# A change to a kernel

A Trainium2 kernel in raw Bass. Each change is traced through the code before it is run; then its result is given, and at the end why.

## The inputs

From the reference program:

~~~python
D_MODEL = 1024
BATCH = 1
SEQ = 512
DEPTH = 1
N_META = 16
BLOCK = 128
MLA_HEADS = 8
QK_NOPE = 64
QK_ROPE = 32
V_HEAD = 64
Q_LORA = 256
KV_LORA = 128
ROPE_THETA = 10000.0
MLA_WIDTH = MLA_HEADS * V_HEAD
CONV_CH = 512
CONV_K = 31
CONV_WIDTH = CONV_CH
MIX_WIDTH = MLA_WIDTH + CONV_WIDTH
IN_COLS = 2 * CONV_CH + Q_LORA + KV_LORA + QK_ROPE
N_KEYS = 128
N_EXPERTS = N_KEYS * N_KEYS
PEER_HEADS = 8
PEER_DK = 128
PEER_DK_HALF = PEER_DK // 2
PEER_TOPK = 16
PEER_CHUNK = 128
NORM_EPS = 1e-6
DEPTH_2 = 2
N_A_LAYERS = DEPTH_2 // 2
N_B_LAYERS = DEPTH_2 - N_A_LAYERS
CONV_WIDTH_2 = 3
FFN_HIDDEN = -(-8 * D_MODEL // (3 * 256)) * 256
N_HEADS = 16
N_KV_GROUPS = 4
HEADS_PER_GROUP = N_HEADS // N_KV_GROUPS
HEAD_DIM = 64
L_CMP = 32
D_CMP = 16
L_SLC = 64
N_SEL = 16
WINDOW = 512
CMP_HIDDEN = 256
Q_BLOCK = 64
N_KV_SETS = 6
RMS_EPS = 1e-5
NEG_INF = -1e30
FORCE_BONUS = 1e4
_drawn_inputs = setup_inputs
def setup_inputs(seed=0):
    out = dict(first_inputs(seed))
    for name, value in second_inputs(seed + 1).items():
        if name != "x":
            out[name + "_2"] = value
    return out
def setup_inputs(seed=0):
    import zlib
    import numpy as np
    out = dict(_drawn_inputs(seed))
    spreads = {}
    factors = {'g_q': 3.397,
     'b_conv_ln': 3.054,
     'g_out_attn': 3.25,
     'g_out_conv': 3.24,
     'g_ffn_norm': 7.147,
     'kv_norm_2': 8.0,
     'cmp_pe_k_2': 22.827,
     'cmp_pe_v_2': 60.604,
     'b_norm_2': 8.0,
     'f_norm_2': 3.506}
    for name, (base, spread) in spreads.items():
        noise = np.random.default_rng([zlib.crc32(name.encode()), seed]).standard_normal(out[name].shape)
        drawn = base * np.exp(spread * noise) if base else spread * noise
        out[name] = __import__('jax').numpy.asarray(drawn.astype(out[name].dtype))
    for name, factor in factors.items():
        out[name] = (out[name] * factor).astype(out[name].dtype)
    return out
~~~

## The kernel

This version passes the check below. Parts that the changes do not touch are left out, as marked.

~~~python
from contextlib import ExitStack
import numpy as np
import concourse.bass as bass
from concourse import mybir
F32 = mybir.dt.float32
F32R = mybir.dt.float32r
F16 = mybir.dt.float16
U32 = mybir.dt.uint32
ALU = mybir.AluOpType
ACT = mybir.ActivationFunctionType
AX = mybir.AxisListType.X
P = 128
# ... lines 13 to 15 left out
NMETA = 16
# ... lines 17 to 19 left out
ST = SEQ // P
# ... lines 21 to 30 left out
NK = 128
# ... lines 32 to 41 left out
HD = 64
# ... lines 43 to 61 left out
class Lined:
    def __init__(self, nc, ctx, prefix=""):
        self.nc, self.ctx, self.prefix, self.n = nc, ctx, prefix, 0
    def __call__(self, name, shape, dt=F32):
        made = self.ctx.enter_context(self.nc.sbuf_tensor(self.prefix + name, shape, dt))
        over = -(-self.nc.sbuf_base // 32) * 32 % LINE
        if over:
            self.n += 1
            self.ctx.enter_context(self.nc.sbuf_tensor(f"{self.prefix}fill{self.n}_{name}", [P, (LINE - over) // 4], F32))
        return made
class Count:
    def __init__(self, eng, sem):
        self.eng, self.sem, self.n = eng, sem, 0
# ... lines 75 to 77 left out
    def wait(self):
        self.eng.wait_ge(self.sem, self.n)
    def link(self, ins):
        self.step(ins)
        self.wait()
# ... lines 83 to 96 left out
        self.feed = Feed(nc, ctx, sb, weights(t))
# ... lines 98 to 104 left out
def weights(t):
    def gu(layer):
        return pieces(t["f_w_gu"][layer * 2 * FT * P:(layer + 1) * 2 * FT * P, :], 2 * FT, D)
    def down(layer):
        rows = pieces(t["f_w_down"][layer * DT * P:(layer + 1) * DT * P, :], DT, F)
        return [w[:, a * P:b * P] for w in rows for a, b in DOWN]
    front_tiles = {("ckv", 0): t["w_ckv"][:, :], ("krope", 0): t["w_krope"][:, :]}
    for name, where, n, cols in (("cq", "w_cq", 2, D), ("q", "w_uq", 4, 4 * P)):
        for c, w in enumerate(pieces(t[where], n, cols)):
            front_tiles[(name, c)] = w
    for c, w in enumerate(pieces(t["w_ab"], 2 * CT, D)):
        front_tiles[("ba"[c % 2], c // 2)] = w
    return [
        ("front", [front_tiles[key] for key in front_order()[0]]),
        ("peer", pieces(t["w_out"], DT, D) + pieces(t["peer_wq"], DT, D)
         + pieces(t["peer_uT"], NK, D) + pieces(t["peer_v"], NK, D)),
        ("short", pieces(t["a_w_in"], 3 * DT, D) + pieces(t["a_w_out"], DT, D)),
        ("ffn0", gu(0) + down(0)),
        ("nsain", pieces(t["w_kraw"], 8, D) + [t["w_v2"][:, i * D:(i + 1) * D] for i in range(DT // 2)]
         + pieces(t["w_q2"], DT - 1, D) + [t["w_gate2"][:, :], t["w_q2"][(DT - 1) * P:DT * P, :]]),
        ("nsaout", pieces(t["b_w_o"], DT, D)),
        ("ffn1", gu(1) + down(1)),
    ]
class Stage:
# ... lines 129 to 140 left out
    def sb(self, name, shape, dt=F32):
        return Lined(self.nc, self.ctx, f"{self.name}_")(name, shape, dt)
    def banks(self, n=8):
        return self.ctx.enter_context(self.nc.psum_tensor(f"{self.name}_psum", [P, n, 512], F32))
# ... lines 145 to 147 left out
class Feed:
    SLOTS = 3
    def __init__(self, nc, ctx, sb, parts):
        self.at = nc.sbuf_base
        self.buf = sb("w", [P, self.SLOTS, D])
        self.hi = sb("w_hi", [P, self.SLOTS, D], F32R)
        self.lo = sb("w_lo", [P, self.SLOTS, D], F32R)
        self.into = [ctx.enter_context(nc.semaphore(f"w_in{i}")) for i in range(self.SLOTS)]
        self.rounded = ctx.enter_context(nc.semaphore("w_rounded"))
        self.split = ctx.enter_context(nc.semaphore("w_split"))
        self.done = ctx.enter_context(nc.semaphore("w_done"))
        self.tiles, self.first, self.count = [], {}, {}
        for name, tiles in parts:
            self.first[name], self.count[name] = len(self.tiles), len(tiles)
            self.tiles += tiles
        self.n_loaded = self.n_rounded = self.n_split = 0
        self.splitter = None
    def load_to(self, sp, m):
        for n in range(self.n_loaded, min(m, len(self.tiles))):
            w = self.tiles[n]
            if n >= self.SLOTS:
                sp.wait_ge(self.split, n - self.SLOTS + 1)
            sp.dma_start(self.buf[:, n % self.SLOTS, 0:w.shape[1]], w).then_inc(self.into[n % self.SLOTS], 16)
        self.n_loaded = max(self.n_loaded, min(m, len(self.tiles)))
    def round_to(self, act, m):
        for n in range(self.n_rounded, min(m, len(self.tiles))):
            c, x = self.tiles[n].shape[1], n % self.SLOTS
            act.wait_ge(self.into[x], 16 * (n // self.SLOTS + 1))
            if n >= self.SLOTS:
                act.wait_ge(self.done, n - self.SLOTS + 1)
            act.activation(self.hi[:, x, 0:c], self.buf[:, x, 0:c], ACT.Copy).then_inc(self.rounded, 1)
        self.n_rounded = max(self.n_rounded, min(m, len(self.tiles)))
    def split_to(self, eng, m):
        for n in range(self.n_split, min(m, len(self.tiles))):
            c, x = self.tiles[n].shape[1], n % self.SLOTS
            if self.splitter is not eng and n:
                eng.wait_ge(self.split, n)
            self.splitter = eng
            eng.wait_ge(self.rounded, n + 1)
# ... lines 187 to 192 stand in the diff
class Part:
    def __init__(self, feed, name):
        self.feed, self.first, self.count = feed, feed.first[name], feed.count[name]
    def load_to(self, sp, m):
        self.feed.load_to(sp, self.first + m)
    def round_to(self, act, m):
# ... lines 199 to 204 stand in the diff
        eng.wait_ge(self.feed.done, self.first + n)
def product(pe, out, w, x, start, stop):
    pe.matmul(out, w[0], x[0], start=start, stop=False)
# ... lines 208 to 212 left out
class SplitLinear:
    def __init__(self, st, slots, tiles, part, name="lin"):
        self.slots, self.tiles, self.ring = slots, tiles, part
# ... lines 216 to 223 left out
        self.done = part.feed.done
        self.free = [st.sem(f"{name}_free{i}") for i in range(len(slots))]
        self.uses = s + 1
    def run(self, pe, only=None):
        for n, x in enumerate(self.tiles):
# ... lines 229 to 238 left out
            if x["folds"] > 1:
                for fold in range(x["folds"]):
                    for i, k in enumerate(x["ks"]):
# ... lines 242 to 245 left out
                        mm = product(pe, self.slots[s][:, fold, 0:pair[0].shape[-1]], (whi[:, c], wlo[:, c]), pair,
# ... lines 247 to 271 left out
class Split:
    def __init__(self, hi, lo):
        self.hi, self.lo = hi, lo
# ... lines 275 to 280 left out
    def write_all(self, dve, own, src, n, there):
        for k in range(n + 1):
            if k:
                own.wait()
# ... lines 285 to 293 left out
class Norm:
# ... lines 295 to 297 left out
        self.ps, self.parts, self.need, self.dim, self.split = ps, parts, need, n * P, split
# ... lines 299 to 350 left out
    def scale(self, dve, own, src, gain, split, out):
# ... lines 352 to 358 left out
        for j in range(self.n + 2):
# ... lines 360 to 366 left out
            own.wait()
            if j >= 2:
                dve.nop().then_inc(out, 1)
# ... lines 370 to 389 left out
class Late:
    def __init__(self, st, name, src, n, eps, gain, ps, need=None, square_gain=None, like=None, bufs=None):
# ... lines 392 to 406 left out
        self.split = st.sem(f"{name}_split")
        self.after = like
# ... lines 409 to 434 left out
    def high_on_act(self, act, to, j0=0, j1=None):
        for j in range(j0, self.n if j1 is None else j1):
            if self.need is not None:
                act.wait_ge(self.need[0], self.need[1](j))
            act.activation(to.hi[:, j, :], self.src(j), ACT.Copy, scale=self.gain(j)).then_inc(self.high, 1)
    def low_on_dve(self, dve, to, j0=0, j1=None):
        for j in range(j0, self.n if j1 is None else j1):
            dve.wait_ge(self.high, j + 1)
            dve.scalar_tensor_tensor(out=to.lo[:, j, :], in0=self.src(j), scalar=self.gain(j),
                                     in1=to.hi[:, j, :].bitcast(F32), op0=ALU.mult, op1=ALU.subtract)\
               .then_inc(self.split, 1)
# ... lines 446 to 464 left out
    def run(self, dve, own, m, there=CT):
# ... lines 466 to 488 left out
def front(kit, out):
    nc, t = kit.nc, kit.t
    with Stage(kit, "front") as st:
# ... lines 492 to 522 left out
        tiles = []
# ... lines 524 to 528 left out
        lin = SplitLinear(st, two_bank_slots(ps, 0, 3), tiles, kit.part("front"))
# ... lines 530 to 538 left out
        with nc.Block() as block:
# ... lines 540 to 555 left out
            def _(pe):
# ... lines 557 to 567 left out
                def vals(j):
                    pe.wait_ge(kv_free, HEADS // 2 if j < 2 else HEADS // 2 + j - 1)
                    lo, m = (NMETA + j * P, P) if j < ST else (0, NMETA)
# ... lines 571 to 588 left out
            def _(act):
# ... lines 590 to 593 left out
                for key in order:
# ... lines 595 to 609 left out
                    elif kind == "q" and c < 2:
# ... lines 611 to 616 left out
                        act.nop().then_inc(free, 1)
# ... lines 618 to 622 left out
                    for what, c in beside.get(key, ()):
                        if what == "kv":
# ... lines 625 to 630 left out
                            act.nop().then_inc(kv_free, 1)
# ... lines 632 to 643 left out
            def _(dve):
                own = Count(dve, own_sem)
                dve.wait_ge(gains_in, 16)
                for j in range(DT + 1):
                    if j:
                        own.wait()
# ... lines 650 to 652 left out
                    if j:
                        dve.scalar_tensor_tensor(out=hn.lo[:, j - 1, :], in0=kit.hT[:, j - 1, :],
                                                 scalar=kit.gain("g_mix_norm", j - 1), in1=hn.hi[:, j - 1, :].bitcast(F32),
                                                 op0=ALU.mult, op1=ALU.subtract).then_inc(mix.out, 1)
# ... lines 657 to 661 left out
                for key in order:
                    kind, c = key
                    if kind == "ckv":
# ... lines 665 to 667 left out
                        dve.nop().then_inc(free, 1)
                    elif kind == "cq":
# ... lines 670 to 672 left out
                        dve.nop().then_inc(free, 1)
# ... lines 674 to 677 left out
                    elif kind == "b":
# ... lines 679 to 685 left out
                        dve.nop().then_inc(free, 1)
                        if c == 0:
                            qn.variance(dve)
                    elif kind == "a":
# ... lines 690 to 693 left out
                        dve.nop().then_inc(free, 1)
# ... lines 695 to 701 left out
                    elif kind == "krope":
# ... lines 703 to 707 left out
                        own.wait()
                        dve.nop().then_inc(free, 1)
                        own.link(dve.tensor_tensor(rot[0:ROPE, 0, :], rot[0:ROPE, 0, :], rot[0:ROPE, 1, :], ALU.add))
                        dve.tensor_tensor(kr[:, :], rot[0:ROPE, 0, :], mix.rs[0:ROPE, :], ALU.mult).then_inc(kr_done, 1)
                    elif kind == "q" and c >= 2:
# ... lines 713 to 718 left out
                        own.wait()
                        dve.nop().then_inc(free, 1)
# ... lines 721 to 724 left out
                        own.wait()
                    if key in TAPS:
                        conv.run(dve, own, TAPS[key], there)
                own.wait()
class Attention:
    def __init__(self, st, items, s_slots, pt_slots, o_slots, pcols, flush, lag=2):
        self.items, self.st = items, st
# ... lines 732 to 825 left out
    def on_dve(self, dve, between=None):
        it, s, n_items = self.items, self.s, len(self.items)
        own = Count(dve, s["steps"])
        back = self.lag - 1
        for n in range(n_items + self.lag + 3):
# ... lines 831 to 845 left out
            if n < n_items:
                cn = slice(n % 4, n % 4 + 1)
                dve.wait_ge(own.sem, masked)
                dve.tensor_reduce(self.nm[:, cn], S[:, x["lo"]:x["hi"]], AX, ALU.min).then_inc(s["maxed"], 1)
            if between is not None:
                between(n)
def mla(kit, io):
    nc = kit.nc
    with Stage(kit, "mla") as st:
# ... lines 855 to 857 left out
        items = []
        off = 512 - NMETA
        for hp in range(HEADS // 2):
            for j in range(ST):
                for h in (2 * hp, 2 * hp + 1):
                    keys = (j + 1) * P
                    items.append(dict(
                        q=io["qT"][:, h, j * P:(j + 1) * P],
                        ks=[(io["kT"][:, h, 0:NMETA], off), (io["kT"][:, h, NMETA:NMETA + keys], 512)],
                        lo=off, hi=512 + keys, mask=(512 + j * P, kit.tri[:, :]),
# ... lines 868 to 889 left out
        first = conv_steps + 1
        with nc.Block() as block:
# ... lines 892 to 913 left out
            def _(act):
# ... lines 915 to 923 left out
                steps = {first + 2: lambda: ln.squares(act), first + 6: lambda: ln.take_root(act), first + 8: silu,
                         first + 12: lambda: cn.take_root(act)}
# ... lines 926 to 929 left out
            def _(dve):
                own, taps = Count(dve, own_sem), Count(dve, conv_sem)
                conv.new_stage()
                def centre():
                    dve.wait_ge(ln_sum, 1)
                    own.link(dve.tensor_scalar(mu[:, :], ps[:, 6, :], 1.0 / CC, None, ALU.mult))
                    for c in range(CT):
                        dve.tensor_tensor(acc[:, c, :], acc[:, c, :], mu[:, :], ALU.subtract).then_inc(centred, 1)
# ... lines 938 to 941 left out
                steps = {first + 1: centre, first + 3: lambda: ln.sum_on_dve(dve), first + 5: lambda: ln.variance(dve),
                         first + 7: lambda: ln.finish(dve, own), first + 9: lambda: cn.sum_on_dve(dve),
                         first + 11: lambda: cn.variance(dve), first + 13: factor,
                         first + 14: lambda: cn.scale(dve, own, cn.src, cn.gain, None, cn.out)}
                def between(n):
                    if n < conv_steps:
                        conv.run(dve, taps, per_step)
                    if n == conv_steps:
                        taps.wait()
# ... lines 951 to 961 left out
DUP = 4
GROUPS = ((64, 448), (32, 416))
STEPS = sum(n for n, first in GROUPS)
# ... lines 965 to 972 stand in the diff
    U0, V0 = 2 * DT, 2 * DT + NK
    with Stage(kit, "peer") as st:
        ps = st.banks()
# ... lines 976 to 978 left out
        def at(name, off, shape, dt=F32):
            return nc.alloc_sbuf_tensor_at(f"peer_{name}", shape, dt, offset=base + off)
        keys = at("keys", 0, [P, PH, NK])
        qT = at("qT", 4096, [P, PH, SEQ])
        sc = at("scores", 20480, [P, NS, NK])
        rest = at("rest", 28672, [P, NS, NK])
# ... lines 985 to 1007 left out
        for g, (n, first) in enumerate(GROUPS):
            s0 = sum(m for m, _ in GROUPS[:g])
            groups.append(dict(n=n, first=first, s0=s0, rep=P // n,
# ... lines 1011 to 1013 left out
        dots = at("dots", small, [P, STEPS])
        share = at("shares", small + 4 * STEPS, [P, STEPS])
        assert small + 8 * STEPS <= 46080 and 2 * DTOK * QUAD * 4 <= 26624
# ... lines 1017 to 1047 left out
        s_copied = st.sem("s_copied")
# ... lines 1049 to 1070 left out
        spread = st.sem("tokens_spread")
        fetched = [st.sem(f"expert_rows_in{i}") for i in range(ROWS)]
        row_used = st.sem("expert_rows_used")
        dotted = st.sem("dots_done")
# ... lines 1075 to 1094 left out
        tiles = [tile(("o", n), by=output(n)) for n in range(DT)]
        tiles += [tile(("q", n), lambda k: [raw.pair(slice(None), k)], need=(fn.split, lambda k: k + 1))
                  for n in range(DT)]
        lin = SplitLinear(st, one_bank_slots(ps, 6, 2) + one_bank_slots(ps, 0, 2), tiles, kit.part("peer"))
        PER = HB // 4
        TURN = Q_WEIGHTS + 1
        blocks, START, of_route = [], [], []
        for r, j in enumerate(ROUTE):
            START.append(Q_WEIGHTS * r + len(blocks))
            mine = list(range(j * P, min((j + 1) * P, DTOK), HB))
            of_route.append(range(len(blocks), len(blocks) + len(mine)))
# ... lines 1106 to 1108 left out
        score_tile, turn_tile, block_tile = {}, {}, {}
        for r in range(ST):
            for half in range(2):
                score_tile[max(START[r] - 4, 0) + half] = (r, half)
# ... lines 1113 to 1118 stand in the diff
        SHARES = STEPS - EARLY + 3
        def second_step(n):
            return n - SHARES - 1 if 0 <= n - SHARES - 1 < STEPS else None
        with nc.Block() as block:
            @block.sync
            def _(sp):
                sp.dma_start(keys[:, :, :], t["peer_keys"].rearrange("p (h n) -> p h n", h=PH)).then_inc(keys_in, 16)
                sp.dma_start(iota[:, :], t["c_iota"]).then_inc(places_in, 16)
                lin.ring.load_to(sp, U0 + 3)
                sp.wait_ge(q_copied, DT)
                sp.dma_start(places[:, :, :], t["c_places"].rearrange("p (a n) -> p a n", a=TOPK)).then_inc(places_in, 16)
                lin.ring.load_to(sp, U0 + 5)
# ... lines 1131 to 1140 left out
                for c in range(NK + 1):
                    lin.ring.load_to(sp, U0 + c + 6)
# ... lines 1143 to 1146 left out
                    if c == TURN + 3:
                        sp.wait_ge(experts_known, 2)
                        sp.wait_ge(rows_copied, 1)
                        for x in groups:
                            n, t0 = x["n"], x["first"] - (SEQ - P)
                            for e in range(x["rep"]):
                                sp.dma_start(x["mine"][e * n:(e + 1) * n, :, :],
                                             chosen[t0:t0 + n, :, e * n:(e + 1) * n]).then_inc(spread, 16)
                                sp.dma_start(x["row"][e * n:(e + 1) * n, :], rows[t0:t0 + n, :]).then_inc(spread, 16)
# ... lines 1156 to 1162 left out
                    if c == NK - 6:
# ... lines 1164 to 1170 left out
                for i in range(AS):
                    sp.wait_ge(a_stored[i], 16 * len(range(i, NK, AS)))
                for n in range(AS, NK):
                    load_act(n)
                    if n % QUAD == QUAD - 2 and 2 <= n // QUAD + 1 < NK // QUAD:
                        load_gates(n // QUAD + 1)
                    lin.ring.load_to(sp, V0 + n)
                lin.ring.load_to(sp, V0 + NK + 3)
            @block.gpsimd
            def _(pool):
                def fetch(s, table):
                    if s >= ROWS:
                        pool.wait_ge(row_used, s - ROWS + 1)
                    x = group_of[s % STEPS]
                    here, at0 = x["mine"], s % STEPS - x["s0"]
                    pool.indirect_dma_start(G[:, s % ROWS, :], None, table,
                                            bass.IndirectOffsetOnAxis(here[:, 0, at0:at0 + 1], 0))\
                        .then_inc(fetched[s % ROWS], 16)
                pool.wait_ge(an.squared, 1)
                pool.tensor_tensor(an.total[:, :], an.total[:, :], an.sq[:, 0, :], ALU.add).then_inc(an.added, CT)
                lin.ring.split_to(pool, 3)
                for n in range(DT):
# ... lines 1193 to 1200 stand in the diff
                lin.run(pe, lambda n: n < 1)
                an.on_pe(pe)
                lin.run(pe, lambda n: 1 <= n < DT)
# ... lines 1204 to 1207 left out
                lin.run(pe, lambda n: n >= DT + 2)
                pe.wait_ge(keys_in, 16)
                pe.wait_ge(q_copied, DT)
# ... lines 1211 to 1217 stand in the diff
                        mm = pe.matmul(ps[:, 4 + h // 4, (h % 4) * NK:(h % 4 + 1) * NK],
                                       qT[lo:lo + P // 2, h, j * P:(j + 1) * P], keys[lo:lo + P // 2, h, :],
                                       start=True, stop=True)
                    mm.then_inc(scored, 1)
                def turn(j):
                    pe.wait_ge(ready, j + 1)
                    if j:
                        pe.wait_ge(taken, 4 * j)
                    for i in range(3):
                        mm = pe.transpose(ps[:, 6, i * P:(i + 1) * P], three[:, i, :], kit.ident[:, :])
# ... lines 1228 to 1234 stand in the diff
                        mm = pe.matmul(to, xn.lo[:, k, last].bitcast(F32), kit.ident[:, :], start=False, stop=True)
                    mm.then_inc(rows_turned, 1)
                def gate_block(b):
                    pe.wait_ge(hot, 3 * (b + 1))
                    for i in range(HB):
# ... lines 1240 to 1242 left out
                        for piece in range(2):
                            mm = pe.matmul(ps[:, 2 + m % 2, (i % 4) * NK:(i % 4 + 1) * NK], O2[:, b % 2, i, :],
# ... lines 1245 to 1247 left out
                for c in range(NK):
                    if c in score_tile:
                        score(*score_tile[c])
# ... lines 1251 to 1256 left out
                    whi, wlo = lin.ring.take(pe, U0 + c)
# ... lines 1258 to 1266 left out
                pe.wait_ge(gelued, NK)
# ... lines 1268 to 1270 left out
                for n in range(NK):
                    whi, wlo = lin.ring.take(pe, V0 + n)
                    pe.wait_ge(w_lo, n + 1)
                    if n == NK - 1:
                        pe.wait_ge(summed, 1)
                    for d in range(DT):
                        p = slice(d * P, (d + 1) * P)
                        mm = product(pe, ps[:, d, 0:DTOK], (whi[:, p], wlo[:, p]),
                                     Ws.pair(slice(None), n % WS, slice(0, DTOK)), n == 0, n == NK - 1)
# ... lines 1280 to 1289 left out
            def _(act):
                act.activation(an.sq[:, 0, :], an.src(CT - 1), ACT.Square).then_inc(an.squared, 1)
                for k in ORDER:
                    g = kit.gain("g_out_attn", k) if k < CT else 1.0
                    act.activation(mix.hi[:, k, :], io["mixT"][:, k, :], ACT.Copy, scale=g).then_inc(mix_high, 1)
# ... lines 1295 to 1304 left out
                def keep_scores(j, half):
                    act.wait_ge(scored, 2 * j + half + 1)
                    if j:
                        act.wait_ge(s_used, j)
                    for i in range(2):
                        act.activation(sc[:, :, :].rearrange("p (h a) n -> p h a n", a=2)[:, 4 * i:4 * i + 4, half, :],
                                       ps[:, 4 + i, :].rearrange("p (h n) -> p h n", h=4), ACT.Copy).then_inc(s_copied, 1)
                def keep_gates(b):
# ... lines 1313 to 1315 left out
                    for i in range(PER):
                        m = PER * b + i
                        act.wait_ge(gated, m + 1)
                        act.activation(Gs[:, s % 2, :, at0 + 4 * i:at0 + 4 * i + 4],
                                       ps[:, 2 + m % 2, :].rearrange("p (t n) -> p n t", n=NK), ACT.Copy).then_inc(gcopied, 1)
# ... lines 1321 to 1338 left out
                act.wait_ge(dotted, 1)
# ... lines 1340 to 1342 left out
            def _(dve):
# ... lines 1344 to 1369 left out
                for n in range(DT):
# ... lines 1371 to 1373 left out
                    dve.nop().then_inc(free, 1)
# ... lines 1375 to 1380 left out
                def hots(b):
# ... lines 1382 to 1384 left out
                    runs = [P, HB, NK // DUP, DUP]
# ... lines 1386 to 1393 left out
                    own.wait()
                    for piece in range(2):
                        dve.tensor_tensor(quads(O1[:, b % 2, piece, :, :]), quads(O1[:, b % 2, 1, :, :]),
# ... lines 1397 to 1403 stand in the diff
                    dve.wait_ge(fetched[s % ROWS], 16 * (s // ROWS + 1))
                    own.step(dve.scalar_tensor_tensor(out=G[:, s % ROWS, :], in0=G[:, s % ROWS, :], scalar=1.0, in1=x["row"][:, :],
                                                      op0=ALU.mult, op1=ALU.mult, accum_out=dots[:, s:s + 1]))
                    own.wait()
                    dve.nop().then_inc(row_used, 1)
                dotted_to = [0]
                def early():
                    if dotted_to[0] == 0:
                        dve.wait_ge(spread, n_spread)
                    if dotted_to[0] < EARLY:
                        first(dotted_to[0])
                        dotted_to[0] += 1
                for r, j in enumerate(ROUTE):
# ... lines 1417 to 1445 stand in the diff
                        own.step(dve.tensor_tensor(
                            cand[:, :, c0:c1].rearrange("p h (a b) -> p h a b", b=b),
                            sv[:, :, 0, a0:a1].unsqueeze(3).to_broadcast([P, PH, a1 - a0, b]),
                            sv[:, :, 1, 0:b].unsqueeze(2).to_broadcast([P, PH, a1 - a0, b]), ALU.add))
                    own.wait()
# ... lines 1451 to 1468 stand in the diff
                                      ALU.subtract).then_inc(shifted, 1)
                    picked = sel[:, :, :].rearrange("p h k -> p (h k)")
                    for i, (amount, op) in enumerate(((4, ALU.logical_shift_right), (15, ALU.bitwise_and),
                                                      (2, ALU.logical_shift_right), (3, ALU.bitwise_and))):
# ... lines 1473 to 1479 stand in the diff
                    own.link(dve.tensor_tensor(abf[:, 2:4, :], abf[:, 2:4, :], abf[:, 0:2, :], ALU.subtract))
                    own.link(dve.tensor_tensor(abf[:, 2:4, :], abf[:, 2:4, :],
                                               second[:, :].unsqueeze(1).to_broadcast([P, 2, PH * TOPK]), ALU.mult))
# ... lines 1483 to 1495 stand in the diff
                            e, e, sif[:, i, :, :].unsqueeze(2).to_broadcast([P, TOPK, TOPK, PH]), ALU.mult))
                    own.wait()
# ... lines 1498 to 1504 stand in the diff
                    dve.scalar_tensor_tensor(
                        out=three[:, 2, :].rearrange("p (k h) -> p h k", h=PH), in0=tops[:, :, :], scalar=GSCALE,
                        in1=tot[:, :].unsqueeze(2).to_broadcast([P, PH, TOPK]), op0=ALU.mult, op1=ALU.mult)\
                        .then_inc(ready, 1)
                    dve.wait_ge(ready, r + 1)
                    if r == 0:
                        dve.scalar_tensor_tensor(out=chosen[:, 0, :], in0=three[:, 0, :], scalar=float(NK), in1=three[:, 1, :],
# ... lines 1512 to 1517 left out
                    for i in range(2):
                        dve.tensor_copy(idx4[:, i, :, :], fourfold(i)).then_inc(taken, 1)
                    dve.tensor_copy(gate4[:, 0, :, :], fourfold(2)).then_inc(taken, 1)
# ... lines 1521 to 1526 stand in the diff
                        if r:
                            early()
                dve.wait_ge(turned, ST)
# ... lines 1530 to 1534 left out
                def second_of(s):
                    u = STEPS + s
                    x = group_of[s]
                    acc = x["acc"]
                    dve.wait_ge(fetched[u % ROWS], 16 * (u // ROWS + 1))
                    own.wait()
                    if s == x["s0"]:
                        ins = dve.tensor_scalar(acc[:, :], G[:, u % ROWS, :], share[:, s:s + 1], None, ALU.mult)
                    else:
                        ins = dve.scalar_tensor_tensor(out=acc[:, :], in0=G[:, u % ROWS, :], scalar=share[:, s:s + 1],
                                                       in1=acc[:, :], op0=ALU.mult, op1=ALU.add)
                    own.step(ins)
                    own.wait()
                    dve.nop().then_inc(row_used, 1)
                while ahead[0] < NK - 2:
                    weights()
# ... lines 1551 to 1556 stand in the diff
                    dve.wait_ge(g_in[q % 2], 16 * (q // 2 + 1))
                    x = Wf[:, n % 2, 0:DTOK]
                    if n >= 2:
                        dve.wait_ge(w_lo, n - 1)
# ... lines 1561 to 1563 left out
                    if first_step(n) is not None:
                        first(first_step(n))
                        if first_step(n) == STEPS - 1:
                            own.wait()
                            dve.nop().then_inc(dotted, 1)
# ... lines 1569 to 1574 left out
                    if second_step(n) is not None:
                        second_of(second_step(n))
                        if second_step(n) == STEPS - 1:
                            dve.nop().then_inc(summed, 1)
                    if n >= WS:
                        lin.ring.done_by(dve, V0 + n - WS + 1)
                    lin.ring.split_to(dve, V0 + n + 1)
# ... lines 1582 to 1585 left out
                lin.ring.split_to(dve, V0 + NK + 2)
# ... lines 1587 to 1590 left out
def short(kit):
    nc, t = kit.nc, kit.t
    with Stage(kit, "short") as st:
# ... lines 1594 to 1608 left out
        tiles = []
# ... lines 1610 to 1614 left out
        lin = SplitLinear(st, one_bank_slots(ps, 0, 6), tiles, kit.part("short"))
        gained = st.sem("gains_made")
        with nc.Block() as block:
# ... lines 1618 to 1639 left out
            def _(act):
# ... lines 1641 to 1652 left out
                for i in range(DT):
# ... lines 1654 to 1658 left out
                    act.nop().then_inc(free, 1)
                lin.ring.round_to(act, len(tiles) + 2)
            @block.vector
            def _(dve):
# ... lines 1663 to 1679 left out
                for i in range(DT):
# ... lines 1681 to 1683 left out
                    dve.nop().then_inc(free, 1)
# ... lines 1685 to 1694 left out
                    dve.nop().then_inc(free, 1)
# ... lines 1696 to 1698 left out
                for n in range(DT):
# ... lines 1700 to 1704 left out
                    dve.nop().then_inc(free, 1)
def ffn(kit, layer, final=None):
    nc, t = kit.nc, kit.t
    with Stage(kit, f"ffn{layer}") as st:
# ... lines 1709 to 1724 left out
        tiles = []
# ... lines 1726 to 1732 left out
        lin = SplitLinear(st, one_bank_slots(ps, 0, 7), tiles, kit.part(f"ffn{layer}"))
        with nc.Block() as block:
# ... lines 1735 to 1774 left out
            def _(dve):
# ... lines 1776 to 1778 left out
                for i in range(FT):
# ... lines 1780 to 1784 left out
                    dve.nop().then_inc(free, 1)
# ... lines 1786 to 1790 left out
                    dve.nop().then_inc(free, 1)
# ... lines 1792 to 1799 left out
                for n in range(DT):
# ... lines 1801 to 1803 left out
                    dve.nop().then_inc(free, 1)
                if last is not None:
                    last.on_dve(dve, own)
def nsa_in(kit, io):
    nc, t = kit.nc, kit.t
    with Stage(kit, "nsain") as st:
# ... lines 1810 to 1852 left out
        tiles = [tile(("k", n), x, need=(kn.split, lambda k: k + 1)) for n in range(8)]
# ... lines 1854 to 1857 left out
        lin = SplitLinear(st, one_bank_slots(ps, 0, 4), tiles, kit.part("nsain"))
# ... lines 1859 to 1863 left out
        with nc.Block() as block:
# ... lines 1865 to 1929 left out
            def _(act):
# ... lines 1931 to 1955 left out
                for j in range(DT):
                    act.activation(hn.hi[:, j, :], kit.real(j), ACT.Copy, scale=kit.gain("b_norm_2", j)).then_inc(b_high, 1)
# ... lines 1958 to 1966 left out
                for n in range(DT):
# ... lines 1968 to 1979 left out
                    if n in (2, 3):
                        for b, g in [(n - 2, g) for g in range(NG)]:
                            act.activation(k2.hi[:, b, g, :], io["kT"][:, b, g, :], ACT.Copy).then_inc(kv_high, 1)
                    if n == 4:
                        for j in range(ST):
                            if j == 0:
                                act.wait_ge(vcopied, ST)
                            act.activation(v2.hi[:, j, :], io["v"][:, j, :], ACT.Copy).then_inc(kv_high, 1)
# ... lines 1988 to 1990 left out
            def _(dve):
# ... lines 1992 to 1999 left out
                for kind in range(2):
                    for n in range(2):
                        slot, free = lin.arrived(dve, ("k", 2 * kind + n))
                        for e in range(2):
                            g, half = 2 * n + e, slice(e * HD, (e + 1) * HD)
                            own.step(dve.tensor_tensor(raw[0:HD, g, :], slot[half, 0, :], rs[half, :], ALU.mult))
                            own.step(dve.tensor_tensor(raw[HD:P, g, 0:SEQ - 1], slot[half, 0, 1:SEQ], rs[half, 1:SEQ], ALU.mult))
                        own.wait()
                        dve.nop().then_inc(free, 1)
# ... lines 2009 to 2017 left out
                    own.wait()
                    dve.nop().then_inc(x_made, 1)
                for n in range(4, 8):
                    slot, free = lin.arrived(dve, ("k", n))
                    for e in range(2):
                        half = slice(e * HD, (e + 1) * HD)
# ... lines 2024 to 2026 left out
                    dve.nop().then_inc(free, 1)
                for j in range(DT):
                    dve.wait_ge(b_high, j + 1)
                    dve.scalar_tensor_tensor(out=hn.lo[:, j, :], in0=kit.real(j), scalar=kit.gain("b_norm_2", j),
                                             in1=hn.hi[:, j, :].bitcast(F32), op0=ALU.mult, op1=ALU.subtract).then_inc(b_out, 1)
                for n in range(DT):
                    slot, free = lin.arrived(dve, ("q", n))
                    for e in range(2):
                        half = slice(e * HD, (e + 1) * HD)
                        dve.scalar_tensor_tensor(out=io["qT"][0:HD, 2 * n + e, :], in0=slot[half, 0, :], scalar=-HD ** -0.5,
                                                 in1=rs[half, :], op0=ALU.mult, op1=ALU.mult).then_inc(q_out, 1)
                    dve.wait_ge(q_out, 2 * (n + 1))
                    dve.nop().then_inc(free, 1)
# ... lines 2040 to 2056 left out
def nsa(kit, io):
    nc, t = kit.nc, kit.t
    with Stage(kit, "nsa") as st:
# ... lines 2060 to 2118 left out
        with nc.Block() as block:
# ... lines 2120 to 2201 left out
            def _(act):
                def high(src, to, at):
                    act.activation(to.hi[at], src, ACT.Copy).then_inc(hi_made, 1)
                act.activation(kc2.hi[:, :, 0:NC], io["kc"][:, :, :], ACT.Copy).then_inc(hi_made, 1)
# ... lines 2206 to 2211 left out
                for s in range(n_units + TL_ + 4):
# ... lines 2213 to 2231 left out
                    if 0 <= n < n_units:
                        g, h, i = units[n]
                        act.wait_ge(turned, n + 1)
                        if h is None:
                            if g:
                                act.wait_ge(summed, plain_to[place[(g * HPG - 1, 0)]])
                            act.activation(ptc.hi[:, :], ps[:, SB + n % TB, :], ACT.Copy).then_inc(pt_hi, 1)
                        else:
# ... lines 2240 to 2242 left out
                            act.activation(pt.hi[:, m % XS, :], ps[:, SB + n % TB, :], ACT.Copy).then_inc(pt_hi, 1)
# ... lines 2244 to 2254 left out
            def _(pool):
                for s in range(n_units + 2):
# ... lines 2257 to 2272 left out
                    if s < n_units and units[s][0] + 1 < NG:
                        g = units[s][0] + 1
                        after = s - place_c[g - 1] - 5
                        if 0 <= after < n_prep:
                            src, to, at = prepared(g)[after]
                            pool.wait_ge(hi_made, 4 + n_prep * g + after + 1)
                            pool.tensor_tensor(to.lo[at], src, to.hi[at].bitcast(F32), ALU.subtract).then_inc(lo_rest, 1)
                out_tiles.split_to(pool, 2)
            @block.vector
            def _(dve):
                own = Count(dve, own_sem)
                dve.tensor_scalar(kc2.hi[:, :, NC:KC], io["kc"][:, :, 0:1], 0.0, None, ALU.mult).then_inc(lo_first, 1)
                dve.tensor_scalar(kc2.lo[:, :, NC:KC], io["kc"][:, :, 0:1], 0.0, None, ALU.mult).then_inc(lo_first, 1)
# ... lines 2286 to 2292 left out
                dve.nop().then_inc(lo_first, 2)
# ... lines 2294 to 2344 left out
                for s in range(n_units + TL_ + 2):
                    if s < n_units:
                        reduce(s)
                    if s == 1:
                        dve.wait_ge(mask_in, 16)
                        for a in range(HPG):
                            own.link(dve.tensor_scalar(vc2.hi[:, a, :], io["vc"][:, :], mask4[:, a:a + 1], None, ALU.mult))
                            dve.nop().then_inc(vc_made, 1)
# ... lines 2353 to 2359 left out
def nsa_out(kit, io):
    nc, t = kit.nc, kit.t
    with Stage(kit, "nsaout") as st:
        ps = st.banks()
        attn = Split(st.sb("attn_hi", [P, DT, SEQ], F32R), st.sb("attn_lo", [P, DT, SEQ], F32R))
        split = st.sem("attn_split")
        lin = SplitLinear(st, one_bank_slots(ps, 0, 6),
                          [tile(("o", n), lambda k: [attn.pair(slice(None), k)], need=(split, lambda k: k + 1))
                           for n in range(DT)], kit.part("nsaout"))
        added, own_sem = st.sem("added"), st.sem("vector_steps")
        with nc.Block() as block:
# ... lines 2371 to 2383 left out
            def _(dve):
                own = Count(dve, own_sem)
                attn.write_all(dve, own, io["attnT"], DT, split)
                for n in range(DT):
# ... lines 2388 to 2390 left out
                    dve.nop().then_inc(free, 1)
# ... lines 2392 to 2553 left out
~~~

## The check

Each version is built for the chip and then run in the instruction-level simulator with its race detector on. The run must end, and the outputs must be finite and agree with the reference within bounds. A version can fail by a data race, a semaphore race, a deadlock, NaN or inf, wrong values, a read of memory that it has not written, or a refusal by the build. The simulator fills memory that was never written with NaN and refuses most reads of bytes that still belong to an earlier tile. The race detector takes semaphore waits and drains, with what follows from them, as order. Queue order serves between TensorE's matmuls and transposes, except in the row-tile case below; on another engine it does not order a compute instruction's write after an earlier compute instruction's read, whatever the distance. It also counts as data races, when nothing orders them, two engines on one PSUM bank and 32-partition quadrant, reads included; two matmuls from different row tiles of one tiling mode into one bank and quadrant; and two Pool instructions in which different Q7 cores both read or both write the same 16 partitions, the cores being counted from each operand's start partition. A wait on an engine's compute instruction covers its earlier compute instructions. Most reads of SBUF or PSUM bytes last written under another tensor's name are refused, padding included.

## Change 1, to the kernel above

~~~diff
--- before.py
+++ after.py
@@ -187,6 +187,14 @@
             eng.tensor_tensor(self.lo[:, x, 0:c], self.buf[:, x, 0:c], self.hi[:, x, 0:c].bitcast(F32),
                               ALU.subtract).then_inc(self.split, 1)
         self.n_split = max(self.n_split, min(m, len(self.tiles)))
+    def split_one(self, eng, n):
+        c, x = self.tiles[n].shape[1], n % self.SLOTS
+        eng.wait_ge(self.split, n)
+        eng.wait_ge(self.rounded, n + 1)
+        eng.tensor_tensor(self.lo[:, x, 0:c], self.buf[:, x, 0:c], self.hi[:, x, 0:c].bitcast(F32),
+                          ALU.subtract).then_inc(self.split, 1)
+        self.n_split = max(self.n_split, n + 1)
+        self.splitter = eng
     def take(self, pe, n):
         pe.wait_ge(self.split, n + 1)
         return self.hi[:, n % self.SLOTS, :], self.lo[:, n % self.SLOTS, :]
@@ -199,6 +207,8 @@
         self.feed.round_to(act, self.first + m)
     def split_to(self, eng, m):
         self.feed.split_to(eng, self.first + m)
+    def split_one(self, eng, n):
+        self.feed.split_one(eng, self.first + n)
     def take(self, pe, n):
         return self.feed.take(pe, self.first + n)
     def done_by(self, eng, n):
@@ -965,8 +975,8 @@
 DTOK = SEQ - STEPS
 ROWS = 4
 ROUTE = (3, 0, 1, 2)
-Q_WEIGHTS = 15
-EARLY = 76
+Q_WEIGHTS = 12
+EARLY = 96
 def peer(kit, io):
     nc, t = kit.nc, kit.t
     NS = 2 * PH
@@ -1113,6 +1123,7 @@
             turn_tile[START[r] + TURN] = r
             for i, b in enumerate(of_route[r]):
                 block_tile[START[r] + TURN + 1 + i] = b
+        scored_first = sum(c <= TURN and half == 0 for c, (r, half) in score_tile.items())
         n_spread = 32 * sum(x["rep"] for x in groups)
         def first_step(n):
             return EARLY + n if EARLY + n < STEPS else None
@@ -1193,8 +1204,20 @@
                     lin.ring.split_to(pool, n + 4)
                     fn.on_pool(pool, n, n + 1)
                 lin.ring.split_to(pool, U0 + 2)
-                pool.wait_ge(spread, n_spread)
-                for s in range(2 * STEPS):
+                fetched_to = 0
+                for r in range(ST):
+                    for n in range(Q_WEIGHTS):
+                        lin.ring.split_one(pool, U0 + START[r] + n + 2)
+                    if r == 1:
+                        pool.wait_ge(spread, n_spread)
+                        fetched_to = ROWS
+                        for s in range(ROWS):
+                            fetch(s, t["peer_u"])
+                    if r:
+                        for s in range(fetched_to, fetched_to + len(of_route[r])):
+                            fetch(s, t["peer_u"])
+                        fetched_to += len(of_route[r])
+                for s in range(fetched_to, 2 * STEPS):
                     fetch(s, t["peer_u"] if s < STEPS else t["peer_v"])
             @block.tensor
             def _(pe):
@@ -1211,7 +1234,7 @@
                 def score(r, half):
                     j = ROUTE[r]
                     pe.wait_ge(s_copied, 4 * r + 2 * half)
-                    if r == 2:
+                    if r == scored_first:
                         pe.wait_ge(rows_copied, 1)
                     for h in range(PH):
                         lo = half * (P // 2)
@@ -1228,7 +1251,7 @@
                     mm.then_inc(turned, 1)
                 def token_rows():
                     last = slice(SEQ - P, SEQ)
-                    pe.wait_ge(s_copied, 8)
+                    pe.wait_ge(s_copied, 4 * scored_first)
                     for k in range(DT):
                         to = ps[:, 4 + k // 4, (k % 4) * P:(k % 4 + 1) * P]
                         pe.matmul(to, xn.hi[:, k, last].bitcast(F32), kit.ident[:, :], start=True, stop=False)
@@ -1397,7 +1420,7 @@
                                           per_token(gate4[:, piece, :, :]), ALU.mult).then_inc(hot, 1)
                 def weights():
                     ahead[0] += 1
-                    lin.ring.split_to(dve, U0 + min(ahead[0] + 2, NK))
+                    lin.ring.split_one(dve, U0 + ahead[0] + 1)
                 ahead = [0]
                 def first(s):
                     x = group_of[s]
@@ -1417,29 +1440,18 @@
                     dve.wait_ge(s_copied, 4 * (r + 1))
                     for i in range(NS):
                         own.step(dve.max(svf[:, i, 0:8], sc[:, i, :]))
-                        if i == 7:
-                            weights()
                     own.wait()
-                    weights()
                     for i in range(NS):
                         own.step(dve.max_index(si[:, i, 0:8], svf[:, i, 0:8], sc[:, i, :]))
                         own.step(dve.match_replace(rest[:, i, :], svf[:, i, 0:8], sc[:, i, :], -3e38))
-                        if i % 6 == 5:
-                            weights()
                     own.wait()
                     dve.nop().then_inc(s_used, 1)
                     for i in range(NS):
                         own.step(dve.max(svf[:, i, 8:16], rest[:, i, :]))
-                        if i == 7:
-                            weights()
                     own.wait()
-                    weights()
                     for i in range(NS):
                         own.step(dve.max_index(si[:, i, 8:16], svf[:, i, 8:16], rest[:, i, :]))
-                        if i == 7:
-                            weights()
                     own.wait()
-                    weights()
                     own.step(dve.tensor_copy(sif[:, :, :, :].rearrange("p i a h -> p h i a"),
                                              si[:, :, :].rearrange("p (h i) a -> p h i a", i=2)))
                     for c0, c1, a0, a1, b in ((0, TOP4 * TOPK, 0, TOP4, TOPK), (TOP4 * TOPK, NCAND, TOP4, TOPK, TOP4)):
@@ -1451,18 +1463,15 @@
                     for h in range(PH):
                         own.step(dve.max(tops[:, h, 0:8], cand[:, h, :]))
                     own.wait()
-                    weights()
                     for h in range(PH):
                         own.step(dve.max_index(sel[:, h, 0:8], tops[:, h, 0:8], cand[:, h, :]))
                         own.step(dve.match_replace(left[:, h, :], tops[:, h, 0:8], cand[:, h, :], -3e38))
                     own.wait()
-                    weights()
                     for h in range(PH):
                         own.step(dve.max(tops[:, h, 8:16], left[:, h, :]))
                     own.wait()
                     for h in range(PH):
                         own.step(dve.max_index(sel[:, h, 8:16], tops[:, h, 8:16], left[:, h, :]))
-                    weights()
                     own.step(dve.tensor_copy(tot[:, :], tops[:, :, 0]))
                     own.wait()
                     dve.tensor_tensor(tops[:, :, :], tops[:, :, :], tot[:, :].unsqueeze(2).to_broadcast([P, PH, TOPK]),
@@ -1473,7 +1482,6 @@
                         own.step(dve.tensor_scalar(ab[:, i, :], picked, amount, None, op))
                     own.wait()
                     own.link(dve.tensor_copy(abf[:, :, :], ab[:, :, :]))
-                    weights()
                     own.step(dve.tensor_scalar(second[:, :], abf[:, 0, :], float(TOP4), None, ALU.is_ge))
                     own.step(dve.tensor_scalar(abf[:, 2, :], abf[:, 2, :], float(TOP4 - TOPK), None, ALU.add))
                     own.wait()
@@ -1483,13 +1491,11 @@
                     own.link(dve.tensor_tensor(ab16[:, :, :, :].rearrange("p i k h -> p i h k"),
                                                abf[:, 0:2, :].rearrange("p i (h k) -> p i h k", h=PH),
                                                abf[:, 2:4, :].rearrange("p i (h k) -> p i h k", h=PH), ALU.add))
-                    weights()
                     for i in range(2):
                         own.step(dve.tensor_tensor(
                             eq[:, i, :, :], ab16[:, i, :, :].rearrange("p k h -> p (k h)").unsqueeze(1)
                             .to_broadcast([P, TOPK, TOPK * PH]), places[:, :, :], ALU.is_equal))
                     own.wait()
-                    weights()
                     for i in range(2):
                         e = eq[:, i, :, :].rearrange("p a (k h) -> p a k h", h=PH)
                         own.step(dve.tensor_tensor(
@@ -1498,7 +1504,6 @@
                     for a in (8, 4, 2):
                         own.link(dve.tensor_tensor(eq[:, :, 0:a, :], eq[:, :, 0:a, :], eq[:, :, a:2 * a, :], ALU.add))
                     own.link(dve.tensor_tensor(three[:, 0:2, :], eq[:, :, 0, :], eq[:, :, 1, :], ALU.add))
-                    weights()
                     dve.wait_ge(exped, r + 1)
                     own.link(dve.tensor_reduce(tot[:, :], tops[:, :, :], AX, ALU.add))
                     own.link(dve.reciprocal(tot[:, :], tot[:, :]))
@@ -1521,6 +1526,7 @@
                     dve.wait_ge(taken, 4 * r + 3)
                     dve.tensor_tensor(gate4[:, 1, :, :], fourfold(2), gate4[:, 0, :, :], ALU.subtract).then_inc(taken, 1)
                     dve.wait_ge(taken, 4 * r + 4)
+                    ahead[0] += Q_WEIGHTS
                     for b in of_route[r]:
                         weights()
                         hots(b)
@@ -1551,6 +1557,9 @@
                     for _ in range(2):
                         early()
                 assert dotted_to[0] == EARLY
+                if EARLY == STEPS:
+                    own.wait()
+                    dve.nop().then_inc(dotted, 1)
                 for n in range(NK):
                     q, i = divmod(n, QUAD)
                     dve.wait_ge(a_in[n % AS], 16 * (n // AS + 1))
~~~

### Trace

1. Hunks in order.
- `Feed.split_one(eng, n)`: one tile, waits on `split` and `rounded`, writes `lo[n % 3]`, increments `split`.
- `Part.split_one`: adds `first`.
- `Q_WEIGHTS` 15 to 12 and `EARLY` 76 to 96: these move `TURN`, `START`, the tile dictionaries, `SHARES`, `first_step` and `second_step`.
- `scored_first`: replaces the literals 2 and 8 in `score` and `token_rows`.
- Pool: splits 12 tiles per route and interleaves the fetches into `G`.
- DVE `weights()`: uses `split_one`. The `weights()` calls inside the sort are removed and `ahead[0] += Q_WEIGHTS` is added.
- DVE: `dotted` is incremented before the V loop if `EARLY == STEPS`.

2. Constants. `STEPS` = 64 + 32 = 96 and `DTOK` = 416. `HB` is not printed. With `HB` = 8 the routes have 4, 16, 16 and 16 blocks. Old `ahead` after the routes is 60 + 52 = 112, leaving 14 trips to 126. The early steps are then 48 + 28 = 76, the old `EARLY`. So `HB` = 8 is consistent with the assert. New: `ahead` = 48 + 52 = 100, 26 trips, 48 + 52 = 100 calls, capped at 96 by `if dotted_to[0] < EARLY`. The assert holds.

3. Is every U tile split exactly once? New `START` = 0, 16, 44, 72.
- `split_to(pool, U0 + 2)` leaves U0 and U0+1 split.
- Route 0: Pool does U0+2 to 13. DVE has `ahead` 12, then 13 to 16, giving U0+14 to 17.
- Route 1: Pool does U0+18 to 29, DVE U0+30 to 45.
- Route 2: Pool does U0+46 to 57, DVE U0+58 to 73.
- Route 3: Pool does U0+74 to 85, DVE U0+86 to 101. The while loop does U0+102 to U0+127.
No gap and no double.

4. Build-time state. The Pool body is traced before the DVE body, leaving `n_split` at U0+86. `split_one` takes its index explicitly, so DVE's earlier tiles are still emitted. After the last one `n_split` = U0+128 = V0 and `splitter` is DVE, so `lin.ring.split_to(dve, V0 + n + 1)` starts at V0. The handover holds.

5. Can two engines incrementing `split` make a wait ambiguous? `eng.wait_ge(self.split, n)` stands before every tile, so increment n+1 follows increment n on either engine. PE's `wait_ge(self.split, n + 1)` and SP's reload wait each have one possible source.

6. Is overwriting `lo[x]` ordered after PE's reads of tile n-3? `rounded >= n + 1` follows ACT's `act.wait_ge(self.done, n - self.SLOTS + 1)`. It also follows the load of `buf` through `into`. The chain covers Pool and DVE alike, and tile n-3's write came before PE's `take`. The operands are those Pool already accepts in `split_to`, all in SBUF and starting at partition 0.

7. Route 0 for a cycle. The score tiles are 0, 1, then 12, 13; the turn is at c = 13 and the blocks at c = 14 to 17. DVE waits `s_copied` 4, which needs PE at c = 0 and 1. Its sort no longer waits on weights. PE reaches c = 13 with U0 to U0+12, all Pool's. `turn` precedes `take`, so DVE's U0+14 comes after the turn without blocking it. Old offsets were the same: turn at 16, DVE's first block tile at 17, first block at 17.

8. Route 1. The turn is at 29 and needs tiles through U0+28; Pool splits through U0+29 before it fetches. SP issues the spread DMAs at c = `TURN + 3` = 16, after loading through U0+21. Loading U0+21 waits for U0+18 split, Pool's first tile of route 1, which needs DVE's U0+17 split and ACT's rounding of U0+18. Pool's U0+29 needs later loads, issued after the spread DMAs, so `pool.wait_ge(spread, n_spread)` comes after them. SP's wait for `experts_known` is met in DVE's route 0 before its `weights()`, as far as the printed order of `chosen` goes.

9. Token rows. `scored_first` counts half 0 at c = 0 and c = 12 with `TURN` = 13, so it is 2; before it would have been c = 0 and 15, also 2. The waits stay `s_copied >= 8` and `rows_copied` at r = 2. The line that calls `token_rows` is left out. Score half 1 of route 1 falls at c = 13 = `TURN`, as 16 did before, so any `TURN`-relative placement keeps its order.

10. Does a fetch block Pool while DVE needs its next split? Route 1: Pool fetches 0 to 3, then 4 to 19; the last waits `row_used` 16. DVE's 16 `early()` calls in route 1 use 0 to 15, supplying exactly 16, and its own tiles U0+30 to 45 need nothing more from Pool. Route 2: fetches 20 to 35, the last waiting 32, and DVE uses 16 to 31. Route 3: fetches 36 to 51, the last waiting 48, and DVE uses 32 to 47. The splits U0+46 to 57 begin after `row_used` 16; meanwhile PE's scores at c = 40 and 41 need only tiles already split by DVE. The remaining fetches wait on 49 and up, served by the while loop and then by `second_of` in the V loop. No cycle appears.

11. Is `G` safe? Fetch s waits `row_used` s-3, incremented by a `nop` after `own.wait()`, so the old row's read is complete. The Trainium skill's DMA page says only the full 16 means the data landed; `wait_ge(fetched[s % ROWS], 16 * (s // ROWS + 1))` asks for that, and a slot never has two fetches in flight. Numbers are unbroken: `fetched_to` ends at 52 and the last loop starts there.

12. Removed `weights()` as separators on DVE. The Trainium skill's VectorE page says its per-instruction drain does not make a same-engine read-after-write safe. After each `max`, `max_index` and `match_replace` loop the `own.wait()` is kept. After the last `max_index` into `sel`, `tensor_copy(tot, tops[:, :, 0])` reads `tops`, already waited on. `link` and `own.wait()` cover `abf`, `ab16`, `eq` and `three` where printed.

13. The V phase. `first_step(n)` is always None, so the old `dotted` increment vanishes; the new branch supplies it once after `own.wait()`. `SHARES` = 3, so `second_step` runs at n = 4 to 99, inside 128, and `summed` is raised at n = 99, before PE's wait at n = 127. U fetches 0 to 95 are consumed before V fetch data.

14. Does ACT reach `act.wait_ge(dotted, 1)` soon enough? If ACT first rounded far past V0+5, DVE waiting for shares near n = 3 would stall it. The rounding before that wait, and the share lines in DVE's V loop, are left out; so are ACT's place for the exponent and the address of `acc`. The printed counterparts are written in `EARLY`, `TURN` and `START`; nothing printed shows a fixed number that fails.

15. Forecast: a pass is expected. The riskiest new access is Pool's write of `lo` alternating with DVE's, closed by `eng.wait_ge(self.split, n)` and `eng.wait_ge(self.rounded, n + 1)`. The remaining doubt is a deadlock from unseen ACT positions after `SHARES` fell from 23 to 3.

Verdict before the run: it passes the check (chance of passing: 77 in 100).

### Result

The version passed the check. It also gave the right result on a Trainium2 chip.

## Why change 1 passed

A near version deadlocked:

~~~text
DeadlockException: Deadlock detected!
simulate(): machine quiescent with 8 timeline(s) still parked — deadlock:
  Core 0: SP waits for PL, PL waits for SP.
  Core 0: SP is stuck at I-2751 (DMACopy, kernel.py:170): w_split (Sem110) is 50 and must be >= 51. PL I-3917 (TensorTensor, kernel.py:194) would add 1, but comes 9 instructions after I-3904, where PL is stuck; 434 more instructions would add to it.
  Core 0: PL is stuck at I-3904 (RegisterMove, just before kernel.py:1196): peer_tokens_spread (Sem151) is 0 and must be >= 192. SP I-2756 (DMACopy, kernel.py:1163) would add 16, but comes 3 instructions after I-2751, where SP is stuck; 11 more instructions would add to it.
[cut]
~~~

From that version to this one (the hunks that bear on the fault; 3 others are left out):

~~~diff
--- before.py
+++ after.py
@@ -1208,12 +1209,13 @@
                     for n in range(Q_WEIGHTS):
                         lin.ring.split_one(pool, U0 + START[r] + n + 2)
-                    if r == 0:
+                    if r == 1:
                         pool.wait_ge(spread, n_spread)
-                        ahead = ROWS
-                    else:
-                        ahead = len(of_route[r])
-                    for s in range(fetched_to, fetched_to + ahead):
-                        fetch(s, t["peer_u"])
-                    fetched_to += ahead
+                        fetched_to = ROWS
+                        for s in range(ROWS):
+                            fetch(s, t["peer_u"])
+                    if r:
+                        for s in range(fetched_to, fetched_to + len(of_route[r])):
+                            fetch(s, t["peer_u"])
+                        fetched_to += len(of_route[r])
                 for s in range(fetched_to, 2 * STEPS):
                     fetch(s, t["peer_u"] if s < STEPS else t["peer_v"])
@@ -1556,4 +1558,7 @@
                         early()
                 assert dotted_to[0] == EARLY
+                if EARLY == STEPS:
+                    own.wait()
+                    dve.nop().then_inc(dotted, 1)
                 for n in range(NK):
                     q, i = divmod(n, QUAD)
~~~

The easiest place to break it is Pool's wait on the token spread, because Pool is now one of the two engines that split the U weights. SP issues the spread DMAs only at `c == TURN + 3` = 16, after `lin.ring.load_to(sp, U0 + c + 6)` has loaded through U0+21. That load waits until U0+18 is split. U0+14 to U0+17 belong to DVE, and U0+18 is Pool's first tile of route 1.

The near version waited under `if r == 0:`, after Pool's U0+13. The front part has 16 tiles, so U0 is tile 32. `w_split` stuck at 50 means U0+17 was the last tile split; the 51 that SP needs is U0+18, whose split Pool still had to issue. Pool was parked on `peer_tokens_spread` at 0, needing 32 × (2 + 4) = 192.

`if r == 1:` moves the wait past Pool's U0+18 to U0+29, so SP reaches the spread first. The deciding rule comes from the code and the message: queues run in order, and each wait stood ahead of the other's increment.

The near version also lacked `if EARLY == STEPS:`. With `EARLY` = 96, `first_step` is always None, so `act.wait_ge(dotted, 1)` would likely have stalled next (not run).

The trace in hindsight. The forecast was right. Step 8 decided it: loading U0+21 needs Pool's U0+18, and Pool waits on `spread` only after U0+29. The near run confirms that edge with 50 against 51. Step 13 found the need for the `dotted` increment in the V phase.

Recounted, these hold: starts 0, 16, 44, 72; 15 old calls per route; 100 early calls capped at 96; fetch waits 16, 32, 48; `SHARES` 23 to 3. 

Step 2 inferred `HB` from the old assert. Steps 8, 9 and 14 leaned on left-out lines: the order of `chosen`, the call of `token_rows`, and ACT's rounding before its `dotted` wait. The pass settles step 14's deadlock doubt for this build; the chip run separately gave right values.

To carry over. When an engine takes over part of a shared weight ring, place each of its other waits by finding which ring tile the signalling engine must load first and which engine splits the tile that frees that slot. When a constant reaches its limit, look for increments made only in a loop branch that no longer runs.
